# A change to a kernel

A Trainium2 kernel in raw Bass. Each change is traced through the code before it is run; then its result is given, and at the end why.

## The inputs

From the reference program:

~~~python
D_MODEL = 1024
BATCH = 1
SEQ = 256
DEPTH = 2
N_EVEN = (DEPTH + 1) // 2
N_ODD = DEPTH // 2
DIFF_HEADS = 4
DIFF_QK_DIM = 64
DIFF_V_DIM = 2 * DIFF_QK_DIM
ATTN_Q_BLOCK = 128
MOBA_HEADS = 4
MOBA_HEAD_DIM = 128
MOBA_BLOCK = 256
MOBA_TOPK = 3
MOBA_Q_CHUNK = 64
DIFF_QK_W = DIFF_HEADS * 2 * DIFF_QK_DIM
DIFF_V_W = DIFF_HEADS * DIFF_V_DIM
MOBA_W = MOBA_HEADS * MOBA_HEAD_DIM
HY_IN_W = 2 * DIFF_QK_W + DIFF_V_W + 3 * MOBA_W
HY_MIX_W = DIFF_V_W + MOBA_W
GLA_HEADS = 4
GLA_K_W = D_MODEL // 2
GLA_V_W = D_MODEL
GLA_DK = GLA_K_W // GLA_HEADS
GLA_DV = GLA_V_W // GLA_HEADS
GLA_GATE_RANK = 16
GLA_GATE_NORM = 16.0
GLA_CHUNK = 64
GLA_IN_W = 2 * GLA_K_W + 2 * GLA_V_W + GLA_GATE_RANK
D_FF = 4 * D_MODEL
ROPE_THETA = 10000.0
LN_EPS = 1e-5
RMS_EPS = 1e-5
DEEPNORM_ALPHA = (2 * DEPTH) ** 0.25
DEEPNORM_BETA = (8 * DEPTH) ** -0.25
N_MIXERS = 2
N_ATTN_LAYERS = (DEPTH + 1) // 2
N_POOL_LAYERS = DEPTH // 2
GRID_W = 64
EPS = 1e-6
HEAD_DIM = 64
N_KV_HEADS = 4
def setup_inputs(seed=0):
    out = dict(first_inputs(seed))
    for name, value in second_inputs(seed + 1).items():
        if name != "x":
            out[name + "_2"] = value
    return out
def setup_inputs(seed=0):
    import zlib
    import numpy as np
    out = dict(_drawn_inputs(seed))
    spreads = {}
    factors = {'diff_subln': 8.0,
     'gla_b_gate': 8.0,
     'gla_norm': 8.0,
     'attn_norm_2': 3.687,
     'attn_q_gain_2': 8.0,
     'attn_k_gain_2': 7.687,
     'xattn_norm_2': 7.551,
     'mem_norm_2': 5.282,
     'ffn_conv_b_2': 2.941}
    for name, (base, spread) in spreads.items():
        noise = np.random.default_rng([zlib.crc32(name.encode()), seed]).standard_normal(out[name].shape)
        drawn = base * np.exp(spread * noise) if base else spread * noise
        out[name] = jnp.asarray(drawn.astype(out[name].dtype))
    for name, factor in factors.items():
        out[name] = (out[name] * factor).astype(out[name].dtype)
    return out
~~~

## The kernel

This version passes the check below. Parts that the changes do not touch are left out, as marked.

~~~python
from contextlib import ExitStack
import numpy as np
import concourse.bass as bass
from concourse import mybir
from concourse.alu_op_type import AluOpType as ALU
ACT = mybir.ActivationFunctionType
AX = mybir.AxisListType.X
F32 = mybir.dt.float32
F32R = mybir.dt.float32r
BF16 = mybir.dt.bfloat16
U8 = mybir.dt.uint8
P = 128
D = 1024
T = 256
TT = T // P
# ... lines 16 to 25 left out
SLAB = 2048
RING = 4
RAWS = 2
LOOKAHEAD = 3
CH = 512
# ... lines 31 to 44 left out
A_NAT = 0
# ... lines 46 to 53 left out
class Stage:
    slabs = frees = readies = 0
    def __init__(self, n, evacs, readies=0):
        self.s0, self.f0, self.r0 = Stage.slabs, Stage.frees, Stage.readies
# ... lines 58 to 60 left out
def plan():
    Stage.slabs = Stage.frees = Stage.readies = 0
    st = {}
    st["hy_in"] = Stage(12, 12, 6)
    st["hy_out"] = Stage(4, 0, 2)
# ... lines 66 to 80 left out
PREPS = ["hy_in", "hy_out", "ffn0", "gla", "gla_out", "ffn1", "mem0", "qkv", "wo", "xq0", "xo0", "conv0", "mem1", "xq1", "xo1", "conv1"]
# ... lines 82 to 93 left out
def build(nc, d):
    st, S = plan()
    out = d["out"]
    with ExitStack() as ctx:
# ... lines 98 to 101 left out
        raw = sb("raw", [P, RAWS, SLAB])
        wh = sb("wh", [P, RING, SLAB], F32R)
        wl = sb("wl", [P, RING, SLAB], F32R)
# ... lines 105 to 136 left out
        ps = [ctx.enter_context(nc.psum_tensor(f"ps{i}", [P, CH], F32)) for i in range(8)]
# ... lines 138 to 145 left out
        def ar(col, *dims):
            n = int(np.prod(dims))
            v = arena[:, col:col + n]
            if len(dims) == 2:
                v = v.rearrange("p (a b) -> p a b", b=dims[1])
            elif len(dims) == 3:
                v = v.rearrange("p (a b c) -> p a b c", b=dims[1], c=dims[2])
            return v
# ... lines 154 to 179 left out
        raw_loaded = [sem(f"raw_loaded{i}") for i in range(RAWS)]
        wh_ready = sem("wh_ready")
        wl_ready = sem("wl_ready")
        slab_used = sem("slab_used")
        bank_free = sem("bank_free")
# ... lines 185 to 206 left out
        rope_done = sem("rope_done")
# ... lines 208 to 215 left out
        moba_free = sem("moba_free")
# ... lines 217 to 252 left out
        HY_PAIRS = []
        for t in range(TT):
            HY_PAIRS += [("diff", t, h) for h in range(4)] + [("moba", t, j) for j in range(2)]
        QK_PAIRS = [("gqa", t, j) for t in range(TT) for j in range(8)]
        XA_PAIRS = [("x", t, j) for t in range(TT) for j in range(2)]
        Q_HY, Q_QK = 0, len(HY_PAIRS)
        Q_XA = [Q_QK + len(QK_PAIRS), Q_QK + len(QK_PAIRS) + len(XA_PAIRS)]
        SCALE = {"diff": 64 ** -0.5, "moba": 128 ** -0.5, "gqa": 64 ** -0.5, "x": 256 ** -0.5}
        HY_FILLS = [(None, 0), (None, 2), ("diff", 0), ("diff", 2)] + [(None, b) for b in (8, 10, 12, 14)]
# ... lines 262 to 289 left out
        def _(sp):
            def load(s, src, view, i=None, step=0):
                if s >= RAWS:
                    sp.wait_ge(wl_ready, at(i, step, s - RAWS + 1))
                sp.dma_start(view(raw, s % RAWS), src).then_inc(raw_loaded[s % RAWS], 16)
            def kview(w):
                return w.rearrange("(k p) n -> p k n", p=P)
            def load_a(s, w, n0, i=None, step=0):
                for half in range(2):
                    load(s + half, kview(w)[:, 4 * half:4 * half + 4, bass.ds(n0, CH)], slab_a, i, step)
            def load_b(s, w, n0, i=None, step=0):
                load(s, kview(w)[:, :, bass.ds(n0, T)], slab_b, i, step)
            def load_dn(s, w, k0, i=None, step=0):
                load(s, kview(w)[:, bass.ds(k0, 2), :], slab_dn, i, step)
            def ffn(s0, w1, w2):
                load_b(s0, w1, 0)
                with sp.Fori(0, (SQ_GROUPS - 2) // 2) as i:
# ... lines 307 to 313 left out
            def conv(s0, w1, w2):
# ... lines 315 to 320 left out
                with sp.Fori(0, (CV_GROUPS - 1) // 4) as i:
# ... lines 322 to 327 left out
            for c, n0 in enumerate((0, 512, 1536, 2048, 1024, 2560)):
                load_a(st["hy_in"].s0 + 2 * c, d["hy_w_in"], n0)
            for c in range(2):
                load_a(st["hy_out"].s0 + 2 * c, d["hy_w_out"], c * CH)
# ... lines 332 to 361 left out
        def _(pool):
# ... lines 363 to 377 left out
                    step(nc.gpsimd.tensor_scalar(dst, src, scale, eps, ALU.mult, ALU.add))
                    nc.gpsimd.tensor_tensor(dst, dst, mhalf[:, 0:nh], ALU.pow).then_inc(rstd_ready, 1)
            def load_mem():
                nc.gpsimd.dma_start(mem, d["mem"][0].rearrange("(t p) d -> p t d", p=P)).then_inc(mem_loaded, 16)
            nc.gpsimd.memset(mhalf[:, :], -0.5).then_inc(pool_init, 1)
            nc.gpsimd.memset(zero_bf[:, :], 0.0).then_inc(pool_init, 1)
            nc.gpsimd.memset(one_row[:, :], 1.0).then_inc(pool_init, 1)
            def key_zeros(kind, js):
                for j in js:
                    ins = nc.gpsimd.memset(key_pairs(kind, j), 0.0)
                ins.then_inc(kz_ready, 1)
            key_zeros("diff", range(4))
            pool.wait_ge(raw_loaded[1], 16)
            small(lam_in[:, :, :], d["diff_lambda"].partition_broadcast(P))
            small(subln[:, :], d["diff_subln"].partition_broadcast(P))
            small(qkg[:, 0, :], d["attn_q_gain"].partition_broadcast(P))
            small(qkg[:, 1, :], d["attn_k_gain"].partition_broadcast(P))
            small(glag[:, :], d["gla_norm"].partition_broadcast(P))
            small(arena[:, HY_SQ:HY_SQ + 8 * P], d["c_levels"])
            for l in range(2):
                for a in range(4):
                    src = d["ffn_conv_w"][l, a] if a < 3 else d["ffn_conv_b"][l]
                    nc.gpsimd.dma_start(cw_rows[:, l, a, :], src.rearrange("(j f) -> j f", f=P)).then_inc(cw_loaded, 16)
# ... lines 401 to 406 stand in the diff
            pool.wait_ge(x_ready, x_count("mix0"))
            gain(4), gain(5)
            step(nc.gpsimd.memset(wup, 0.0))
            nc.gpsimd.dma_start(qk_hi[112:128, 0:512], d["gla_w_gate_up"]).then_inc(gla_small, 16)
            nc.gpsimd.dma_start(bgate, d["gla_b_gate"].unsqueeze(0)).then_inc(gla_small, 16)
            nc.gpsimd.memset(arena[:, GL_ATT:GL_ATT + 1024], 0.0).then_inc(pool_init, 1)
            norm("ln_ffn0", 1, 1.0 / D, EPS_LN)
            pool.wait_ge(x_ready, x_count("ffn0"))
            gain(6), gain(7)
            pool.wait_ge(b_copied, TT)
            for lv in range(1, len(LEVELS) + 2):
                s = (LEVELS + [P])[lv - 1]
                b2, e2 = two(ar(GL_B, 4, T), s), two(gE[:, lv % 2], s)
                mid = b2[:, :, 0, s - 1:s].to_broadcast([P, 4 * T // (2 * s), s])
                if lv >= 3:
                    pool.wait_ge(zlev_ready, lv - 2)
                ins = nc.gpsimd.tensor_tensor(e2[:, :, 0, :], mid, b2[:, :, 0, :], ALU.subtract)
                if s < P:
                    ins = nc.gpsimd.tensor_tensor(e2[:, :, 1, :], b2[:, :, 1, :], mid, ALU.subtract)
                ins.then_inc(d_ready, 1)
            norm("gla_heads", 4, 1.0 / 256, EPS_RMS1)
            pool.wait_ge(xn_ready, xn_count("gla_heads"))
            key_zeros("gqa", range(0, 8, 2))
# ... lines 430 to 464 left out
        def _(act):
# ... lines 466 to 470 left out
            def split(s, i=None, dstep=0):
                if s >= S:
                    return
                act.wait_ge(raw_loaded[s % RAWS], at(i, 16 * dstep // RAWS, 16 * (s // RAWS + 1)))
                if s >= RING:
                    act.wait_ge(slab_used, at(i, dstep, s - RING + 1))
                nc.scalar.activation(wh[:, s % RING, :], raw[:, s % RAWS, :], ACT.Copy).then_inc(wh_ready, 1)
# ... lines 478 to 483 left out
            def copy_a(stage, k, dst, i=None, nstep=0, base=0):
                s = stage.s0 + k[1]
                act.wait_ge(bank_ready, at(i, nstep, stage.r0 + k[0] + 1))
                nc.scalar.activation(dst(0), ps[base + 2 * (k[0] % 2)][:, :], ACT.Copy).then_inc(bank_free, 1)
                act.wait_ge(slab_used, at(i, 2 * nstep, s + 2))
                nc.scalar.activation(dst(1), ps[base + 2 * (k[0] % 2) + 1][:, :], ACT.Copy).then_inc(bank_free, 1)
            def copy_b(stage, j, dst, scale=1.0, base=0):
                act.wait_ge(slab_used, stage.s0 + j + 1)
                nc.scalar.activation(dst, bank2(base + j % 4), ACT.Copy, scale=scale).then_inc(bank_free, 1)
            def splits(stage, a, b):
                for j in range(a, b):
                    split(stage.s0 + j + LOOKAHEAD)
# ... lines 496 to 506 left out
            def blocks(base, fills, bank=4, fs=None):
                for f in fs or range(0, len(fills), 2):
                    kind, n = fills[f]
                    act.wait_ge(blk_T, base + f + 1)
                    if kind:
                        for a in range(2):
                            kp = key_pairs(kind, n + a * (2 if kind == "gqa" else 1))
                            for u in range(2):
                                hs = slice(64 * u, 64 * u + 64)
                                ins = nc.scalar.activation(kp[hs, u, :], bank2(bank + f % 4)[hs, a, :], ACT.Copy)
                    else:
                        ins = nc.scalar.activation(qk[:, n:n + 2, :], bank2(bank + f % 4), ACT.Copy)
                    ins.then_inc(blk_act, 1)
            def softmax(pairs, q0):
                def copy_pT(q):
                    kind, t, j = pairs[q - q0]
                    if kind != "diff":
                        return
                    w = width(kind, t)
                    act.wait_ge(pT_ready, q + 1)
                    if q >= 2:
                        act.wait_ge(pv_done, q - 1)
                    nc.scalar.activation(ar(HY_PT, 2, CH)[:, q % 2, 0:w], ps[ring(kind) + q % 2][:, 0:w], ACT.Copy).then_inc(wT_copied, 1)
                for q, (kind, t, j) in enumerate(pairs, q0):
                    w = width(kind, t)
                    pa, pt = pbuf(kind)
                    c = cols(kind, j)
                    act.wait_ge(nb_ready, q + 1)
                    if q >= 2:
                        act.wait_ge(pT_ready, q - 1)
                    for u in range(2):
                        ins = nc.scalar.activation(ar(pa, 2, 2, T)[:, q % 2, u, 0:w], bank2((q - q0) % ring(kind))[:, u, 0:w], ACT.Exp,
                                                   bias=nb[:, t, c + u:c + u + 1],
                                                   scale=qsc[:, t, 0, c + u:c + u + 1] if kind == "gqa" else SCALE[kind],
                                                   accum_out=rs[:, t, c + u:c + u + 1])
                    ins.then_inc(exp_done, 1)
                    if q > q0:
                        copy_pT(q - 1)
            def ffn(name, base):
# ... lines 546 to 548 left out
                def group(g, i=None):
                    up = s0 + 2 * g - 1 if g else s0
                    act.wait_ge(slab_used, at(i, 4, up + 1))
                    nc.scalar.activation(r[:, g % 2, :], ps[g % 2][:, :], ACT.Relu).then_inc(bank_free, 1)
                    act.wait_ge(hid_sq, at(i, 2, base + g + 1))
                    nc.scalar.activation(hh[:, g % 2, :, :].rearrange("p k t -> p (k t)"), h[:, g % 2, :], ACT.Copy).then_inc(hid_hi, 1)
                split(s0 + LOOKAHEAD)
                group(0)
                with act.Fori(0, (SQ_GROUPS - 2) // 2) as i:
                    for g in (1, 2):
                        split(s0 + 2 * g - 1 + LOOKAHEAD, i, 4)
                        split(s0 + 2 * g + LOOKAHEAD, i, 4)
# ... lines 561 to 565 left out
            def conv(name, l, base, cbase):
# ... lines 567 to 569 left out
                def mid(bank, dst, ft, i):
                    for a in range(2):
                        f = at(i, 8, ft + a)
                        ins = nc.scalar.activation(dst[:, a, :], bank2(bank)[:, a, :], ACT.Identity,
                                                   scale=cw[:, l, 1, bass.ds(f, 1)], bias=cw[:, l, 3, bass.ds(f, 1)])
                    ins.then_inc(conv_mid, 1)
                def group(g, i=None):
                    up = s0 + 3 * g - 1 if g else s0
                    if g:
                        split(up + LOOKAHEAD, i, 12)
                    act.wait_ge(slab_used, at(i, 12, up + 1))
                    mid(2 * (g % 2), cg[:, g % 2], 2 * g, i)
                    split(up + 1 + LOOKAHEAD if g else up + LOOKAHEAD, i, 12)
                    act.wait_ge(bank_free, at(i, 8, stage.f0 + 4 + 2 * g + 1))
                    nc.scalar.activation(sg[:, g % 2, :], cg[:, g % 2].rearrange("p a t -> p (a t)"), ACT.Silu).then_inc(gate_act, 1)
                    act.wait_ge(slab_used, at(i, 12, up + 2))
                    mid(2 * (g % 2) + 1, cv[:, g % 2], FT2 + 2 * g, i)
                    if g < CV_GROUPS - 1:
                        split(up + 2 + LOOKAHEAD if g else up + 1 + LOOKAHEAD, i, 12)
                    act.wait_ge(hid_sq, at(i, 4, base + g + 1))
                    nc.scalar.activation(hh[:, g % 2, :, :].rearrange("p k t -> p (k t)"), h[:, g % 2, :], ACT.Copy).then_inc(hid_hi, 1)
                group(0)
                n = (CV_GROUPS - 1) // 4
                with act.Fori(0, n) as i:
                    for g in range(1, 5):
                        group(g, i)
                for g in range(1 + 4 * n, CV_GROUPS):
                    group(g)
                splits(stage, 3 * CV_GROUPS - 2, 3 * CV_GROUPS)
            nc.scalar.dma_start(con[:, 0:C_ROPE_D], d["c_table"][:, 0:C_ROPE_D]).then_inc(con_loaded, 16)
            split(0)
            prep("hy_in")
# ... lines 602 to 617 stand in the diff
                nc.scalar.activation(ar(HY_SQ, TT, CH)[:, t, :], ps[out_bank("diff", t, 0)][:, :], ACT.Square).then_inc(sq_done, 1)
            splits(st["hy_out"], 0, 1)
            prep("hy_out")
            splits(st["hy_out"], 1, 3)
            prep("ffn0")
            splits(st["hy_out"], 3, 4)
            ffn("ffn0", 0)
            ln_squares(0)
            prep("gla")
            splits(st["ffn0"], 2 * SQ_GROUPS - 1, 2 * SQ_GROUPS)
            g = st["gla"]
            splits(g, 0, 1)
            act.wait_ge(slab_used, g.s0 + 1)
            nc.scalar.activation(hlow, bank2(2)[:, 1, :], ACT.Copy).then_inc(bank_free, 1)
            def qk_copy(j):
                splits(g, 1 + j, 2 + j)
                act.wait_ge(slab_used, g.s0 + 2 + j)
                nc.scalar.activation(qk[:, 2 * j:2 * j + 2, :], bank2((3 + j) % 4 if j < 3 else 2), ACT.Copy,
                                     scale=P ** -0.5 if j < 2 else 1.0).then_inc(bank_free, 1)
            qk_copy(0)
            for t in range(TT):
                act.wait_ge(z_ready, t + 1)
                step(nc.scalar.activation(gTmp[:, t, :], ps[4 + t][:, :], ACT.Abs))
# ... lines 641 to 657 left out
            for k in range(8):
# ... lines 659 to 661 left out
                if k % 2:
                    c = k // 2
                    copy_a(g, (c, 5 + 2 * c), lambda t: ar(A_NAT, TT, 2048)[:, t, c * CH:(c + 1) * CH])
            for t in range(TT):
                rv = ar(A_NAT, TT, 2048)[:, t, D:2 * D]
                act.wait_ge(bank_free, g.f0 + 4 + 5 + 8)
# ... lines 668 to 688 left out
            def mem_values(l, c, base):
                copy_a(st[f"mem{l}"], (c, 4 + 2 * c), lambda t: ar(XA_V, TT, D)[:, t, c * CH:(c + 1) * CH], base=base)
# ... lines 691 to 705 left out
            nat = ar(A_NAT, TT, 1536)
            for c, (h0, nh) in enumerate(QK_HEADS):
                splits(g, 2 * c, 2 * c + 2)
                copy_a(g, (c, 2 * c), lambda t: nat[:, t, QKV_COLS[c]:QKV_COLS[c] + CH], base=4)
                for t in range(TT):
                    e = 2 * c + t
                    act.wait_ge(bank_free, g.f0 + 4 + e + 1)
                    if e >= 2:
                        act.wait_ge(var_ready, norm_count("qk_k", 0) + e - 2)
                    nc.scalar.activation(ar(QK_SQ, 2, CH)[:, e % 2, 0:64 * nh], nat[:, t, 64 * h0:64 * (h0 + nh)], ACT.Square).then_inc(sq_done, 1)
                if c == 1:
                    blocks(8, QK_FILLS, 0, (0,))
            blocks(8, QK_FILLS, 0, (2, 4))
            splits(st["wo"], 0, 1)
            softmax(QK_PAIRS, Q_QK)
            prep("wo")
            splits_stats(st["wo"], "wo")
            for l in range(2):
# ... lines 724 to 731 left out
                softmax(XA_PAIRS, Q_XA[l])
# ... lines 733 to 759 left out
        def _(dve):
# ... lines 761 to 766 left out
            def split(s, i=None, dstep=0):
                if s >= S:
                    return
                dve.wait_ge(wh_ready, at(i, dstep, s + 1))
                nc.vector.tensor_tensor(wl[:, s % RING, :], raw[:, s % RAWS, :], wh[:, s % RING, :].bitcast(F32), ALU.subtract)\
                    .then_inc(wl_ready, 1)
            def splits(stage, a, b):
                for j in range(a, b):
                    split(stage.s0 + j + LOOKAHEAD)
            def prep(name, base=0, ts=range(TT)):
                for t in ts:
                    for half in range(2):
                        dve.wait_ge(xh_done, 4 * PREPS.index(name) + 2 * t + half + 1)
                        part = slice(4 * half, 4 * half + 4), slice(t * P, (t + 1) * P)
                        nc.vector.tensor_tensor(xl[:, part[0], part[1]], bank4(base + t + 2 * half), xh[:, part[0], part[1]].bitcast(F32),
                                                ALU.subtract).then_inc(bank_free, 1)
# ... lines 783 to 795 left out
            def ln_center(kind, l, t):
                gg = gain(f"ln_{kind}_g{l}")
                dve.wait_ge(var_ready, norm_count(f"ln_{kind}{l}", t))
                step(nc.vector.scalar_tensor_tensor(X[:, t, :], X[:, t, :], mv[:, t, 0:1], gg, ALU.subtract, ALU.mult))
# ... lines 800 to 864 left out
            def blocks(base, fills, bank=4, fs=None):
                for f in fs or range(1, len(fills), 2):
                    kind, n = fills[f]
                    dve.wait_ge(blk_T, base + f + 1)
                    if kind:
                        for a in range(2):
                            kp = key_pairs(kind, n + a * (2 if kind == "gqa" else 1))
                            for u in range(2):
                                hs = slice(64 * u, 64 * u + 64)
                                ins = nc.vector.tensor_copy(kp[hs, u, :], bank2(bank + f % 4)[hs, a, :])
                    else:
                        ins = nc.vector.tensor_copy(qk[:, n:n + 2, :], bank2(bank + f % 4))
                    ins.then_inc(blk_dve, 1)
            def softmax(pairs, q0, after):
                def post(q):
                    kind, t, j = pairs[q - q0]
                    w = width(kind, t)
                    if kind == "diff":
                        c = cols(kind, j)
                        p = ar(pbuf(kind)[0], 2, 2, T)[:, q % 2]
                        dve.wait_ge(exp_done, q + 1)
                        step(nc.vector.reciprocal(rr[:, t, c:c + 2], rs[:, t, c:c + 2]))
                        sync()
                        step(nc.vector.tensor_scalar(p[:, 1, 0:w], p[:, 1, 0:w], rr[:, t, c + 1:c + 2], lam[:, 2:3], ALU.mult, ALU.mult))
                        sync()
                        nc.vector.scalar_tensor_tensor(p[:, 0, 0:w], p[:, 0, 0:w], rr[:, t, c:c + 1], p[:, 1, 0:w],
                                                       ALU.mult, ALU.subtract).then_inc(diff_w, 1)
                    else:
                        dve.wait_ge(pT_ready, q + 1)
                        if q >= 2:
                            dve.wait_ge(pv_done, q - 1)
                        nc.vector.tensor_copy(ar(pbuf(kind)[1], 2, CH)[:, q % 2, 0:2 * w], ps[ring(kind) + q % 2][:, 0:2 * w]).then_inc(pT_copied, 1)
                for q, (kind, t, j) in enumerate(pairs, q0):
                    w = width(kind, t)
                    c = cols(kind, j)
                    dve.wait_ge(scores_ready, q + 1)
                    step(nc.vector.tensor_reduce(mx[:, t, c:c + 2], bank2((q - q0) % ring(kind))[:, :, 0:w], AX, ALU.max))
                    sync()
                    if kind == "gqa":
                        ins = nc.vector.tensor_tensor(nb[:, t, c:c + 2], mx[:, t, c:c + 2], qsc[:, t, 1, c:c + 2], ALU.mult)
                    else:
                        ins = nc.vector.tensor_scalar(nb[:, t, c:c + 2], mx[:, t, c:c + 2], -SCALE[kind], None, ALU.mult)
                    ins.then_inc(nb_ready, 1)
                    if q > q0:
                        post(q - 1)
                    if q >= q0 + 3:
                        after(q - q0 - 3)
                post(q0 + len(pairs) - 1)
                for k in range(len(pairs) - 3, len(pairs)):
                    after(k)
# ... lines 915 to 928 left out
            def ffn(name, base):
# ... lines 930 to 932 left out
                def group(g, i=None):
                    dve.wait_ge(bank_free, at(i, 2, stage.f0 + 4 + g + 1))
                    nc.vector.tensor_tensor(h[:, g % 2, :], r[:, g % 2, :], r[:, g % 2, :], ALU.mult).then_inc(hid_sq, 1)
                    dve.wait_ge(hid_hi, at(i, 2, base + g + 1))
                    nc.vector.tensor_tensor(hl[:, g % 2, :, :].rearrange("p k t -> p (k t)"), h[:, g % 2, :],
                                            hh[:, g % 2, :, :].rearrange("p k t -> p (k t)").bitcast(F32), ALU.subtract).then_inc(hid_lo, 1)
                split(s0 + LOOKAHEAD)
                group(0)
                with dve.Fori(0, (SQ_GROUPS - 2) // 2) as i:
                    for g in (1, 2):
                        split(s0 + 2 * g - 1 + LOOKAHEAD, i, 4)
                        split(s0 + 2 * g + LOOKAHEAD, i, 4)
# ... lines 945 to 949 left out
            def conv(name, l, base, cbase):
# ... lines 951 to 953 left out
                def taps(bank, dst, ft, e, i):
                    dve.wait_ge(conv_mid, at(i, 8, cbase + e + 1))
                    for a in range(2):
                        ins = nc.vector.scalar_tensor_tensor(dst[:, a, 1:T], bank2(bank)[:, a, 0:T - 1], cw[:, l, 0, bass.ds(at(i, 8, ft + a), 1)],
# ... lines 958 to 960 left out
                    for a in range(2):
                        ins = nc.vector.scalar_tensor_tensor(dst[:, a, 0:T - 1], bank2(bank)[:, a, 1:T], cw[:, l, 2, bass.ds(at(i, 8, ft + a), 1)],
                                                             dst[:, a, 0:T - 1], ALU.mult, ALU.add)
                    ins.then_inc(bank_free, 1)
                def group(g, i=None):
                    up = s0 + 3 * g - 1 if g else s0
                    if g:
                        split(up + LOOKAHEAD, i, 12)
                    taps(2 * (g % 2), cg[:, g % 2], 2 * g, 2 * g, i)
                    split(up + 1 + LOOKAHEAD if g else up + LOOKAHEAD, i, 12)
                    taps(2 * (g % 2) + 1, cv[:, g % 2], FT2 + 2 * g, 2 * g + 1, i)
                    dve.wait_ge(gate_act, at(i, 4, CV_GROUPS * l + g + 1))
                    dve.wait_ge(bank_free, at(i, 8, stage.f0 + 4 + 2 * g + 2))
                    nc.vector.tensor_tensor(h[:, g % 2, :], sg[:, g % 2, :], cv[:, g % 2].rearrange("p a t -> p (a t)"), ALU.mult).then_inc(hid_sq, 1)
                    if g < CV_GROUPS - 1:
                        split(up + 2 + LOOKAHEAD if g else up + 1 + LOOKAHEAD, i, 12)
                    dve.wait_ge(hid_hi, at(i, 4, base + g + 1))
                    nc.vector.tensor_tensor(hl[:, g % 2, :, :].rearrange("p k t -> p (k t)"), h[:, g % 2, :],
                                            hh[:, g % 2, :, :].rearrange("p k t -> p (k t)").bitcast(F32), ALU.subtract).then_inc(hid_lo, 1)
                group(0)
                n = (CV_GROUPS - 1) // 4
                with dve.Fori(0, n) as i:
# ... lines 983 to 988 left out
            prep("hy_in")
            split(1), split(2)
            g = st["hy_in"]
            nat = ar(A_NAT, TT, 3072)
# ... lines 993 to 995 left out
            pairs4 = lam_in[:, :, :].rearrange("p (a b) w -> p a b w", b=2)
            step(nc.vector.tensor_tensor(pairs4[:, :, 0, :], pairs4[:, :, 0, :], pairs4[:, :, 1, :], ALU.mult))
            sync()
            nc.vector.tensor_reduce(lam[:, 2:4], pairs4[:, :, 0, :], AX, ALU.add).then_inc(lam_sum, 1)
            dve.wait_ge(con_loaded, 16)
            nc.vector.tensor_copy(maskbf, cmask).then_inc(maskbf_ready, 1)
            nc.vector.tensor_copy(identbf, ident).then_inc(maskbf_ready, 1)
            dve.wait_ge(rope_loaded, 16)
            for k in range(2):
                gk = qkg[:, k, :]
                step(nc.vector.tensor_tensor(ropeg[:, 2 * k, :, :], rope_x[0], gk.unsqueeze(1).to_broadcast([P, TT, 64]), ALU.mult))
                for a in range(2):
                    def half(v, b):
                        return v.rearrange("p t (x b h) -> p (t x) b h", b=2, h=16)[:, :, b, :]
                    gs = gk.rearrange("p (x b h) -> p x b h", b=2, h=16)[:, :, 1 - a, :]
                    for t in range(TT):
                        so = ropeg[:, 2 * k + 1, t, :].rearrange("p (x b h) -> p x b h", b=2, h=16)[:, :, a, :]
                        si = rope_x[1][:, t, :].rearrange("p (x b h) -> p x b h", b=2, h=16)[:, :, a, :]
                        step(nc.vector.tensor_tensor(so, si, gs, ALU.mult))
            step(nc.vector.tensor_scalar(subln[:, :], subln[:, :], 1.0 - LAMBDA_INIT, None, ALU.mult))
            splits(g, 4, 6)
            dve.wait_ge(bank_free, g.f0 + 4 + 4)
# ... lines 1018 to 1044 stand in the diff
                    .then_inc(var_ready, 1)
            for t in range(TT):
                if t:
                    moba_out(t)
                dve.wait_ge(rstd_ready, t + 1)
                dst = xn[:, t, 0:CH].rearrange("p (h w) -> p h w", w=P)
                step(nc.vector.tensor_tensor(dst, bank4(out_bank("diff", t, 0)), rstd[:, t, 0:4].unsqueeze(2).to_broadcast([P, 4, P]), ALU.mult))
                sync()
# ... lines 1053 to 1058 stand in the diff
            splits(st["hy_out"], 3, 4)
            ffn("ffn0", 0)
            ln_ffn(0, 0)
            prep("gla")
            splits(st["ffn0"], 2 * SQ_GROUPS - 1, 2 * SQ_GROUPS)
            g = st["gla"]
            splits(g, 0, 2)
            gg = ar(GL_G, TT, CH)
            for t in range(TT):
                dve.wait_ge(ln_done, t + 1)
                nc.vector.scalar_tensor_tensor(gg[:, t, :], ps[4 + t][:, :], 0.0, gTmp[:, t, :], ALU.min, ALU.subtract).then_inc(g_ready, 1)
            splits(g, 2, 5)
            att = ar(GL_ATT, TT, 4, P)
            dve.wait_ge(pool_init, 4)
            def decayed(lv):
                s = (LEVELS + [P])[lv - 1]
                z2, e2 = two(ar(GL_Z, 2, 4, T)[:, lv % 2], s), two(gE[:, lv % 2], s)
                q2, k2 = two(qk[:, 0:4, :], s), two(qk[:, 4:8, :], s)
                dve.wait_ge(e_ready, lv)
                if lv >= 3:
                    dve.wait_ge(lv_ready, 2 * (lv - 2) + 2)
                nc.vector.tensor_tensor(z2[:, :, 0, :], k2[:, :, 0, :], e2[:, :, 0, :], ALU.mult)
                nc.vector.tensor_tensor(z2[:, :, 1, :], q2[:, :, 1, :], e2[:, :, 1, :], ALU.mult).then_inc(zlev_ready, 1)
# ... lines 1082 to 1094 left out
            for t in range(TT):
                rv = ar(A_NAT, TT, 2048)[:, t, D:2 * D].rearrange("p (h w) -> p h w", w=T)
# ... lines 1097 to 1102 left out
            for t in range(TT):
# ... lines 1104 to 1109 left out
                nc.vector.tensor_tensor(xn[:, t, :], xn[:, t, :], ar(A_NAT, TT, 2048)[:, t, D:2 * D], ALU.mult).then_inc(xn_ready, 1)
# ... lines 1111 to 1125 left out
            nat = ar(A_NAT, TT, 1536)
# ... lines 1127 to 1131 left out
            def axial(c, t):
                h0, nh = QK_HEADS[c]
                k = 2 if c == 0 else 0
                x = nat[:, t, 64 * h0:64 * (h0 + nh)]
# ... lines 1136 to 1151 left out
            for t in range(TT):
                x3 = nat[:, t, D:D + 256].rearrange("p (h w) -> p h w", w=64)
# ... lines 1154 to 1161 left out
                ins.then_inc(rope_done, 1)
            for c in (1, 2):
                splits(g, 2 * c, 2 * c + 2)
                for t in range(TT):
                    dve.wait_ge(bank_free, g.f0 + 4 + 2 * c + t + 1)
                    dve.wait_ge(rope_done, 4 + 2 * (c - 1) + t + 1)
                    x, tmp = axial(c, t)
                    nc.vector.tensor_tensor(x, x, tmp, ALU.add).then_inc(rope_done, 1)
                if c == 1:
                    blocks(8, QK_FILLS, 0, (1,))
                for t in range(TT):
                    head_sums(c, t)
            blocks(8, QK_FILLS, 0, (3, 5))
# ... lines 1175 to 1185 left out
            softmax(QK_PAIRS, Q_QK, lambda k: qk_heads(0) if k == 7 else None)
# ... lines 1187 to 1191 left out
            for l in range(2):
# ... lines 1193 to 1204 left out
                softmax(XA_PAIRS, Q_XA[l], lambda k: None)
# ... lines 1206 to 1242 left out
        def _(pe):
            def slab(s, i=None, step=0):
                pe.wait_ge(wl_ready, at(i, step, s + 1))
            def prep(src, w, v, base=0, warm=0, ts=range(TT)):
                for t in ts:
                    if t:
                        stay_warm(warm, 4)
# ... lines 1250 to 1255 left out
            def stay_warm(n, bank):
                for _ in range(n):
                    nc.tensor.matmul(ps[bank][:, :], zero_bf[:, 0:P], zero_bf[:, :], start=True, stop=True)
            def chunk_a(stage, c, j, i=None, cstep=0, free=None, base=0, between=None):
                for half in range(2):
                    s = stage.s0 + j + half
                    slab(s, i, 2 * cstep)
                    wa, wb = slab_a(wh, s % RING), slab_a(wl, s % RING)
                    for t in range(TT):
                        if half == 0:
                            pe.wait_ge(bank_free, at(i, 2 * cstep, (stage.f0 if free is None else free) + 2 * c + t + 1))
                        if free is None and c == 0:
                            pe.wait_ge(bank_free, stage.f0 + (4 if half else 2 * t + 1))
# ... lines 1269 to 1280 left out
            def project_out(stage, src, w, v):
                for t in range(TT):
                    ts = slice(t * P, (t + 1) * P)
                    prep(src, w, v, ts=(t,))
                    for c in range(2):
                        for half in range(2):
                            s = stage.s0 + 2 * c + half
                            slab(s)
                            if c == 0:
                                pe.wait_ge(bank_free, stage.f0 + 2 * t + half + 1)
                            wa, wb = slab_a(wh, s % RING), slab_a(wl, s % RING)
# ... lines 1292 to 1301 left out
            def slab_up(s, bank, tiles=(0, 1), i=None, step=0, stage=None):
                slab(s, i, step)
                wa, wb = slab_b(wh, s % RING), slab_b(wl, s % RING)
                for a in tiles:
                    o = bank2(bank)[:, a, :]
                    cs = slice(a * P, (a + 1) * P)
                    for kt in range(KT):
                        if stage and a == tiles[0] and kt % 4 == 0:
                            pe.wait_ge(bank_free, stage.f0 + 3 + kt // 4)
# ... lines 1311 to 1317 left out
            def down_part(s, par, t, c, last=False):
                wa, wb = slab_dn(wh, s % RING), slab_dn(wl, s % RING)
# ... lines 1320 to 1334 left out
            def ffn(name, base):
                stage = st[name]
                s0 = stage.s0
                def up(g, i=None):
                    pe.wait_ge(bank_free, at(i, 2, stage.f0 + g + 3))
# ... lines 1340 to 1345 left out
                with pe.Fori(0, (SQ_GROUPS - 2) // 2) as i:
# ... lines 1347 to 1364 left out
            def conv(name, base):
                stage = st[name]
                s0 = stage.s0
                def up(g, i=None):
                    s = s0 + 3 * g - 1 if g else s0
                    for a in range(2):
                        pe.wait_ge(bank_free, at(i, 8, stage.f0 + 2 * g + a + 1))
                        slab_up(s + a, 2 * (g % 2) + a, i=i, step=12, stage=None if g or a else stage)
                def down(g, i=None, last=False):
                    pe.wait_ge(hid_lo, at(i, 4, base + g + 1))
                    slab_down(s0 + 3 * g + 4 if not last else s0 + 3 * g + 2, g % 2, i, 12, last)
                open_down()
                up(0)
                n = (CV_GROUPS - 1) // 4
                with pe.Fori(0, n) as i:
                    for g in range(1, 5):
                        up(g, i)
                        down(g - 1, i)
                for g in range(1 + 4 * n, CV_GROUPS):
                    up(g)
                    down(g - 1)
                down(CV_GROUPS - 1, last=True)
            def blocks(base, fills, src, w, v, warm=0, warm_at=0, bank=4, fs=None):
                ea = (base + 1) // 2
# ... lines 1389 to 1395 stand in the diff
                    if f >= 4:
                        pe.wait_ge(blk_act if f % 2 == 0 else blk_dve, ea + (f - 4) // 2 + 1)
                    for a in range(2):
                        for t in range(TT):
                            ins = nc.tensor.transpose(bank2(bank + f % 4)[:, a, t * P:(t + 1) * P], src(2 * f + a, t), ident)
                    ins.then_inc(blk_T, 1)
                if fs[-1] == len(fills) - 1:
                    pe.wait_ge(blk_act, ea + (len(fills) + 1) // 2)
                    pe.wait_ge(blk_dve, ea + len(fills) // 2)
            def scores(q, bank, kind, t, j):
                w = width(kind, t)
                if kind == "x" and t == 0:
                    pe.wait_ge(bank_free, st[f"xq{Q_XA.index(q - j)}"].f0 + 4 + 2 * (j + 1))
                ts = slice(t * P, (t + 1) * P)
                both = bank2(bank)[:, :, 0:w]
                if kind in ("diff", "moba"):
                    nc.tensor.matmul(bank2(bank)[:, :, ts], identbf, maskbf.unsqueeze(1).to_broadcast([P, 2, P]), start=True, stop=False, skip_group_check=True)
                if kind == "diff":
                    ins = nc.tensor.matmul(both, qk[:, j, ts], key_pairs(kind, j)[:, :, 0:w], start=False, stop=True, skip_group_check=True)
                elif kind == "gqa":
                    ins = nc.tensor.matmul(both, qk[:, j, ts], key_pairs(kind, j), start=True, stop=True)
                else:
                    for u in range(2):
                        o = bank2(bank)[:, u, 0:w]
# ... lines 1420 to 1441 left out
            def values(q, kind, t, j, v):
# ... lines 1443 to 1447 left out
                if kind == "moba" and t:
                    pe.wait_ge(moba_free, 1)
                if kind == "gqa" and t and j >= 4:
                    pe.wait_ge(xn_ready, xn_count("qk_heads", 0))
                bank = ps[out_bank(kind, t, j)]
                for u in range(1 if kind == "diff" else 2):
                    h = j if kind == "diff" else 2 * j + u
                    if kind == "diff":
                        o, vc, vw = bank[:, j * P:(j + 1) * P], 2048 + j * P, P
                    elif kind == "moba":
                        o, vc, vw = bank[:, h * P:(h + 1) * P], 2560 + h * P, P
                    elif kind == "gqa":
                        o, vc, vw = bank[:, (h % 8) * 64:(h % 8 + 1) * 64], 1280 + (h // 4) * 64, 64
                    else:
                        o, vc, vw = bank[:, u * T:(u + 1) * T], h * T, T
# ... lines 1463 to 1473 left out
                        scores(q0 + a, a % n, *pairs[a])
                    probs_T(q0 + k, *pair)
                    if k:
                        values(q0 + k - 1, *pairs[k - 1], v)
                values(q0 + len(pairs) - 1, *pairs[-1], v)
            def x_at(name):
                return lambda t: x_count(name, t)
            def xn_at(name):
                return lambda t: xn_count(name, t)
            pe.wait_ge(pool_init, 2)
            stay_warm(14, 4)
            pe.wait_ge(con_loaded, 16)
            prep(X, x_loaded, lambda t: 16)
            stay_warm(14, 4)
            with pe.Fori(0, 3) as i:
                for c in range(2):
                    chunk_a(st["hy_in"], c, 2 * c, i, 2)
            pe.wait_ge(cw_loaded, 16 * 8)
            for l in range(2):
                for a in range(4):
                    c = (4 * l + a) * 2 * FT2
                    ins = nc.tensor.transpose(ps[7][:, c:c + 2 * FT2], cw_rows[:, l, a, :], con[0:2 * FT2, C_IDENT:C_IDENT + 2 * FT2])
            ins.then_inc(cw_T, 1)
# ... lines 1497 to 1503 stand in the diff
            prep(X, x_ready, x_at("mix0"), warm=14)
            ffn("ffn0", 0)
            stay_warm(10, 0)
            prep(X, x_ready, x_at("ffn0"), warm=10)
            g = st["gla"]
            slab_up(g.s0, 2, tiles=(1,), stage=g)
            slab_up(g.s0 + 1, 3)
            pe.wait_ge(gla_small, 32)
            pe.wait_ge(pool_init, 3)
            pe.wait_ge(bank_free, g.f0 + 5)
            for t in range(TT):
                nc.tensor.matmul(ps[4 + t][:, :], one_row[:, :], bgate, start=True, stop=False)
                nc.tensor.matmul(ps[4 + t][:, :], hlow[:, t * P:(t + 1) * P], wup, start=False, stop=True).then_inc(z_ready, 1)
            slab_up(g.s0 + 2, 0)
            slab_up(g.s0 + 3, 1)
            for t in range(TT):
                pe.wait_ge(g_ready, t + 1)
                for h in range(4):
                    ins = nc.tensor.matmul(bank4(6 + t)[:, h, :], ar(GL_G, TT, CH)[:, t, h * P:(h + 1) * P], tri, start=True, stop=True)
                ins.then_inc(b_ready, 1)
            slab_up(g.s0 + 4, 2)
            def level(lv):
# ... lines 1526 to 1528 left out
                if lv == 0:
                    pe.wait_ge(bank_free, g.f0 + 9)
# ... lines 1531 to 1546 left out
            pe.wait_ge(bank_free, g.f0 + 8)
            for c in range(4):
                chunk_a(g, c, 5 + 2 * c, free=g.f0 + 5, between=lambda half: level(2 * c + half))
            level(8)
            vv = ar(A_NAT, TT, 2048)
            att = ar(GL_ATT, TT, 4, P)
            pe.wait_ge(bank_free, g.f0 + 4 + 5 + 8)
# ... lines 1554 to 1562 left out
            stay_warm(18, 4)
            project_out(st["gla_out"], xn, xn_ready, xn_at("gla_heads"))
            prep(X, x_ready, x_at("mix1"), warm=14)
# ... lines 1566 to 1571 left out
            def mem_values(l, base):
                for c in range(2):
                    chunk_a(st[f"mem{l}"], c, 4 + 2 * c, free=st[f"mem{l}"].f0 + 4, base=base)
# ... lines 1575 to 1577 left out
            pe.wait_ge(bank_free, st["mem0"].f0 + 10)
            stay_warm(16, 0)
            nat = ar(A_NAT, TT, 1536)
            def qk_blocks(fs, warm=0):
                blocks(8, QK_FILLS, lambda b, t: kd[:, t, b * P:(b + 1) * P] if b < 4 else nat[:, t, (b - 4) * P:(b - 3) * P],
                       rope_done, lambda f: 4 + 2 * (f // 2 + 1), warm=warm, warm_at=4, bank=0, fs=fs)
# ... lines 1584 to 1588 left out
            qk_blocks(range(2, 6), warm=12)
            attention(QK_PAIRS, Q_QK, nat)
            project_out(st["wo"], xn, xn_ready, xn_at("qk_heads"))
            for l in range(2):
                g = st[f"xq{l}"]
                prep(xn, xn_ready, xn_at(f"xattn{l}"), warm=0 if l else 14)
# ... lines 1595 to 1598 left out
                prep(xn, xn_ready, xn_at(f"ffn{l}"), warm=14)
                conv(f"conv{l}", 2 * SQ_GROUPS + CV_GROUPS * l)
                if l == 0:
# ... lines 1602 to 1614 left out
                    pe.wait_ge(bank_free, st["mem1"].f0 + 8)
# ... lines 1616 to 1687 left out
~~~

## The check

Each version is built for the chip and then run in the instruction-level simulator with its race detector on. The run must end, and the outputs must be finite and agree with the reference within bounds. A version can fail by a data race, a semaphore race, a deadlock, NaN or inf, wrong values, a read of memory that it has not written, or a refusal by the build. The simulator fills memory that was never written with NaN and refuses most reads of bytes that still belong to an earlier tile. The race detector takes semaphore waits and drains, with what follows from them, as order. Queue order serves between TensorE's matmuls and transposes, except in the row-tile case below; on another engine it does not order a compute instruction's write after an earlier compute instruction's read, whatever the distance. It also counts as data races, when nothing orders them, two engines on one PSUM bank and 32-partition quadrant, reads included; two matmuls from different row tiles of one tiling mode into one bank and quadrant; and two Pool instructions in which different Q7 cores both read or both write the same 16 partitions, the cores being counted from each operand's start partition. A wait on an engine's compute instruction covers its earlier compute instructions. Most reads of SBUF or PSUM bytes last written under another tensor's name are refused, padding included.

## Change 1, to the kernel above

~~~diff
--- before.py
+++ after.py
@@ -401,6 +401,10 @@
             pool.wait_ge(rope_done, 4)
             for k in range(4):
                 gain(k)
+            k = st["hy_out"].s0 + LOOKAHEAD - 1
+            pool.wait_ge(wh_ready, k + 1)
+            pool.wait_ge(wl_ready, k)
+            nc.gpsimd.tensor_tensor(wl[:, k % RING, :], raw[:, k % RAWS, :], wh[:, k % RING, :].bitcast(F32), ALU.subtract).then_inc(wl_ready, 1)
             pool.wait_ge(pool_init, 3)
             norm("hy_heads", 4, 1.0 / 128, EPS_RMS1)
             norm("ln_mix0", 1, 1.0, EPS_LN, ln=True)
@@ -602,16 +606,21 @@
             split(1), split(2)
             nc.scalar.dma_start(con[:, C_ROPE_D:C_ALL], d["c_table"][:, C_ROPE_D:C_ALL]).then_inc(rope_loaded, 16)
             g = st["hy_in"]
-            with act.Fori(0, 3) as i:
+            nat = ar(A_NAT, TT, 3072)
+            with act.Fori(0, 2) as i:
                 for c in range(2):
                     split(g.s0 + 2 * c + LOOKAHEAD, i, 4)
                     split(g.s0 + 2 * c + 1 + LOOKAHEAD, i, 4)
-                    copy_a(g, (c, 2 * c), lambda t: ar(A_NAT, TT, 3072)[:, t, bass.ds(i * 1024 + c * CH, CH)], i, 2)
+                    copy_a(g, (c, 2 * c), lambda t: nat[:, t, bass.ds(i * 1024 + c * CH, CH)], i, 2)
+            for c in (4, 5):
+                splits(g, 2 * c, min(2 * c + 2, 11))
+                copy_a(g, (c, 2 * c), lambda t: nat[:, t, c * CH:(c + 1) * CH])
             act.wait_ge(cw_T, 1)
             nc.scalar.activation(cw[:, :, :, :].rearrange("p l a j -> p (l a j)"), ps[7][:, 0:16 * FT2], ACT.Copy).then_inc(cw_done, 1)
             act.wait_ge(lam_sum, 1)
             nc.scalar.activation(lam[:, 0:2], lam[:, 2:4], ACT.Exp).then_inc(lam_exp, 1)
             blocks(0, HY_FILLS)
+            splits(g, 11, 12)
             softmax(HY_PAIRS, Q_HY)
             for t in range(TT):
                 act.wait_ge(pv_done, Q_HY + 6 * t + 4)
@@ -1018,27 +1027,24 @@
             for t in range(TT):
                 rope(nat[:, t, 0:1024], xn[:, 0, :], 16, 32, rope_d[0][:, t, :], rope_d[1][:, t, :]).then_inc(rope_done, 1)
                 dve.wait_ge(rope_done, t + 1)
-            splits(g, 6, 10)
+            splits(g, 6, 8)
             dve.wait_ge(bank_free, g.f0 + 4 + 8)
             for t in range(TT):
                 rope(nat[:, t, 1024:2048], xn[:, 0, :], 8, 64, rope_m[0][:, t, :], rope_m[1][:, t, :]).then_inc(rope_done, 1)
                 dve.wait_ge(rope_done, 2 + t + 1)
+                splits(g, 8 + t, 9 + t)
+            splits(g, 10, 11)
+            blocks(0, HY_FILLS)
             dve.wait_ge(lam_exp, 1)
             step(nc.vector.tensor_tensor(lam[:, 2:3], lam[:, 0:1], lam[:, 1:2], ALU.subtract))
             sync()
             step(nc.vector.tensor_scalar(lam[:, 2:3], lam[:, 2:3], LAMBDA_INIT, None, ALU.add))
-            blocks(0, HY_FILLS)
             def moba_out(t):
                 dve.wait_ge(pv_done, Q_HY + 6 * t + 6)
                 step(nc.vector.reciprocal(rr[:, t, 8:12], rs[:, t, 8:12]))
                 sync()
                 return heads_out(xn[:, t, CH:D], ps[out_bank("moba", t, 0)][:, :], 8, 4, P, t)
-            def beside_hy(k):
-                if k in (0, 2):
-                    splits(st["hy_in"], 10 + k // 2, 11 + k // 2)
-                if k == 5:
-                    moba_out(0).then_inc(moba_free, 1)
-            softmax(HY_PAIRS, Q_HY, beside_hy)
+            softmax(HY_PAIRS, Q_HY, lambda k: moba_out(0).then_inc(moba_free, 1) if k == 5 else None)
             for t in range(TT):
                 dve.wait_ge(sq_done, t + 1)
                 nc.vector.tensor_reduce(var[:, t, 0:4], ar(HY_SQ, TT, CH)[:, t, :].rearrange("p (h w) -> p h w", w=P), AX, ALU.add)\
@@ -1053,6 +1059,7 @@
                 nc.vector.tensor_tensor(dst, dst, subln[:, :].unsqueeze(1).to_broadcast([P, 4, P]), ALU.mult).then_inc(xn_ready, 1)
                 prep("hy_out", ts=(t,))
                 if t == 0:
+                    dve.wait_ge(wl_ready, st["hy_out"].s0 + LOOKAHEAD)
                     splits(st["hy_out"], 0, 1)
             ln_mix(0, st["hy_out"])
             prep("ffn0")
@@ -1389,7 +1396,7 @@
                 fs = fs or range(len(fills))
                 for f in fs:
                     if f == warm_at:
-                        stay_warm(warm, 3 if bank == 4 else 7)
+                        stay_warm(warm, 0 if bank else 7)
                     pe.wait_ge(w, v(f))
                     if base == 0 and f == 3:
                         pe.wait_ge(cw_done, 1)
@@ -1497,7 +1504,8 @@
             nat = ar(A_NAT, TT, 3072)
             pe.wait_ge(kz_ready, 1)
             pe.wait_ge(maskbf_ready, 2)
-            blocks(0, HY_FILLS, lambda b, t: nat[:, t, b * P:(b + 1) * P], rope_done, lambda f: 2 if f < 4 else 4, warm=12, warm_at=4)
+            pe.wait_ge(bank_free, st["hy_in"].f0 + 4 + 9)
+            blocks(0, HY_FILLS, lambda b, t: nat[:, t, b * P:(b + 1) * P], rope_done, lambda f: 2 if f < 4 else 4, warm=6, warm_at=3)
             attention(HY_PAIRS, Q_HY, nat)
             stay_warm(6, 0)
             project_out(st["hy_out"], xn, xn_ready, xn_at("hy_heads"))
~~~

### Trace

1. Hunks in order.
- Pool: after the four gains it subtracts one slab into `wl`; `k = 12 + 3 - 1 = 14`, `wl`/`wh` slot 2, `raw` slot 0, with waits on `wh_ready` and `wl_ready` and one `wl_ready` increment.
- ACT: `Fori(0, 3)` becomes two trips plus a static `c = 4, 5`; slab 14's split moves behind `blocks`.
- DVE: splits of slabs 9 to 13 are rearranged, `blocks` moves before the `lam` arithmetic, and `beside_hy` becomes a lambda.
- DVE: a wait on `wl_ready` is added before `splits(st["hy_out"], 0, 1)`.
- PE: `stay_warm` in `blocks` targets bank 0 instead of 3 when `bank` is 4.
- PE: a wait on `bank_free` is added, and the HY call uses `warm=6, warm_at=3`.

2. Is each slab split exactly once on ACT? `split(0)`, `split(1), split(2)` come first. Trip 0 gives 3,4,5,6 and trip 1 gives 7,8,9,10. For c=4, `splits(g, 8, 10)` gives 11,12. For c=5, `splits(g, 10, 11)` gives 13. After `blocks`, `splits(g, 11, 12)` gives 14. `splits(st["hy_out"], 0, 1)` then gives 15. The sequence is complete and increasing, so `wh_ready` value n still names slab n-1.

3. Do the static copies match the old third trip? The old i=2 had `bank_ready` at 4+c+1, banks 2c and 2c+1, columns 2048+512c. The new c=4 waits `bank_ready` 5, reads `ps[0]`, waits `slab_used` 10, reads `ps[1]`, and writes column 2048. c=5 waits 6 and 12, reads banks 2 and 3, and writes column 2560. They are identical.

4. Coverage of `wl`. On DVE, `splits(g, 4, 6)` is 7,8 and `splits(g, 6, 8)` is 9,10. Within the rope loop, t=0 gives 11 and t=1 gives 12. `splits(g, 10, 11)` gives 13. Pool makes 14, and DVE resumes at 15. The lines for slabs 3 to 6 are left out and unchanged. DVE thus brings `wl_ready` to 14, Pool to 15, and DVE's next to 16.

5. Can the two incrementing engines race on `wl_ready`? Pool has `pool.wait_ge(wl_ready, k)`, that is 14, which only DVE's slab 13 completes. DVE's following increment sits behind `dve.wait_ge(wl_ready, st["hy_out"].s0 + LOOKAHEAD)`, 15, which only Pool can complete. Every value therefore has one maker. Lower waits by SP and PE need DVE increments only.

6. Are Pool's operands safe? `wh_ready` 15 covers ACT's copy of slab 14, which itself waited for the `raw_loaded[0]` value 128. Slot 2 of `wl` last held slab 10. ACT's split 14 waited `slab_used` 11, so PE's reads of it are finished, and Pool inherits that order. DVE's earlier write of slot 2 lies below `wl_ready` 14. PE reads slab 14 after `wl_ready` 15. SP loads slab 16 over `raw[0]` after `wl_ready` 15, hence after Pool's read. ACT rewrites `wh` slot 2 for slab 18 after `slab_used` 15, which PE reaches only after Pool. SP's load of slab 15 needs 14 and goes to `raw[1]`, whose reader was slab 13. All accesses are ordered.

7. Is the instruction legal on Pool? It has two SBUF inputs and an SBUF output, all 128 partitions from start 0, with no PSUM operand. The Trainium skill's GPSIMD Engine Reference describes `tensor_tensor` there, slower than VectorE, each core on its own 16 partitions. The dtypes are those of DVE's split. Nothing depends on an earlier Pool instruction's output, so the warning about consecutive Pool instructions is not met.

8. Deadlock around the ring? Slab 11: SP's load needs `wl_ready` 10 (slab 9), which DVE makes before waiting `bank_free` 12. Slab 9 and 10 need ACT trip 1, whose copies for c=2 need `slab_used` 6, satisfied from `wl_ready` 6. ACT's split 10 needs `slab_used` 7 and raw slab 10, loaded after `wl_ready` 9. DVE has slabs 7,8 split before its `bank_free` 8 wait. Slab 13 on ACT needs its load, after `wl_ready` 12 (slab 11). DVE makes that after the first moba rope, which needs only `bank_free` 12, the copies of c=0..3. ACT issues slab 11's split before any c=4 copy. PE's slab 11 needs `wl_ready` 12, also met. The last copies then finish.

9. Does moving `blocks` close a cycle? PE's f=3 waits `cw_done`, and ACT gives that after the copies, needing `cw_T` from PE earlier in its queue. ACT then needs `lam_sum`, which DVE gave long before. DVE's `blocks` waits `blk_T` only. Its later `lam_exp` wait is met by ACT before ACT's own `blocks`. ACT's split 14 needs a load after `wl_ready` 13 (slab 12), made before DVE's `blocks`. Pool needs that split and DVE's slab 13, neither of which needs Pool's later norms. No cycle appears.

10. Is DVE data ordering lost by the move? The last rope is followed by `dve.wait_ge(rope_done, 2 + t + 1)`, which covers earlier DVE writes and reads. The `lam` result is written through `step`, and `softmax` runs `step(...)`, `sync()` before `post` reads `lam[:, 2:3]`. The write of `lam[:, 2:3]` follows `lam_exp`, hence ACT's read of `lam[:, 2:4]`. The lambda still raises `moba_free` once, at k=5, which values for t=1 await.

11. Does warming bank 0 collide? `bank_free` gets 4 from `prep`, then one per copy. Value 13 is the ninth copy, c=4, t=0, reading `ps[0]`. The added wait `st["hy_in"].f0 + 4 + 9` is exactly that. Bank 0's next accessor is `scores`, later in the PE queue, with consumers waiting `scores_ready`. Bank 1 may still be read by ACT, but warming does not touch it. The transposes use banks 4 to 7, and bank 7 at f=3 still waits `cw_done`. The PSUM page of the Trainium skill makes collisions a matter of bank and quadrant, and these are different banks. `blocks` ends on `blk_act`, after all copies, so banks 1 to 3 stay safe for `attention`.

12. Other callers: QK uses `bank=0`, still warming bank 7. A hidden caller with another bank is not printed. The new local `nat` on ACT is rebound later before its QKV use, and copy lambdas are evaluated at once.

13. Forecast: the riskiest new access is Pool's write of `wl` slot 2 between DVE's splits. It is closed by `pool.wait_ge(wl_ready, k)`, `pool.wait_ge(wh_ready, k + 1)` and DVE's wait for 15. The PSUM warming is closed by the wait for 13. A pass is expected.

Verdict before the run: it passes the check (chance of passing: 88 in 100).

### Result

The version passed the check.

## Why change 1 passed

A near version failed with a data race:

~~~text
PsumBankConflict: PSUM bank conflict (core 0): PE WRITE(ps3) and the earlier Activation READ(ps3) both use PSUM bank 3, partitions 0-31, and nothing orders them: the earlier instruction is Activation instruction #32 and engine PE is only synchronized with Activation instructions through #26.
Prior Instruction I-937 : ACT Activation wait:S[slab_used]>=12 out=[dt.float32@arena_set+5632:[[9728, 128], [1, 512]]] in=[dt.float32@ps3_set:[[512, 128], [1, 512]], 0, 1, 0] func=ActivationFunctionType.Copy  update:S[bank_free]++1
[cut]
~~~

From that version to this one:

~~~diff
--- before.py
+++ after.py
@@ -1397,5 +1397,5 @@
                 for f in fs:
                     if f == warm_at:
-                        stay_warm(warm, 3 if bank == 4 else 7)
+                        stay_warm(warm, 0 if bank else 7)
                     pe.wait_ge(w, v(f))
                     if base == 0 and f == 3:
@@ -1505,4 +1505,5 @@
             pe.wait_ge(kz_ready, 1)
             pe.wait_ge(maskbf_ready, 2)
+            pe.wait_ge(bank_free, st["hy_in"].f0 + 4 + 9)
             blocks(0, HY_FILLS, lambda b, t: nat[:, t, b * P:(b + 1) * P], rope_done, lambda f: 2 if f < 4 else 4, warm=6, warm_at=3)
             attention(HY_PAIRS, Q_HY, nat)
~~~

PE's warm-up matmuls inside `blocks` are the weakest place. The change sets `warm_at=3`, and in the loop `stay_warm` comes before `pe.wait_ge(cw_done, 1)`. The original kernel warmed at f=4. By then PE had passed the f=3 wait on `cw_done`, which ACT raises after all its HY copies.

The near version warmed bank 3 at f=3. `rope_done` 2 needs only `bank_free` 8, so it says nothing about the copies for c=4 and c=5. The message names ACT's read of `ps3` with `slab_used>=12`. That is the second copy of c=5: bank 2·(5 % 2) + 1 = 3, wait 10 + 2 = 12. It is instruction #32, while PE was synchronized only through #26.

This version warms bank 0. Its last HY copy is c=4, t=0, the ninth. With four increments from the HY prep, that copy raises `bank_free` to 4 + 9 = 13. `pe.wait_ge(bank_free, st["hy_in"].f0 + 4 + 9)` orders it before the warm-up. ACT may still be reading banks 1 to 3, which the warm-up leaves alone.

The deciding rule is in the message and the PSUM page: unordered accesses by two engines to one bank and quadrant conflict.

The trace in hindsight. The forecast was right. Step 11 decided it: the ninth copy reads `ps[0]` and brings `bank_free` to 13, and the later bank readers lie outside the warm-up. It did not spell out that warming at f=3 now precedes `cw_done`, which is why the added wait matters. Step 4 left slabs 3 to 6 to lines not printed, and step 12 could not exclude a hidden caller with another bank. The simulator pass settles both doubts for the checker, along with the Pool split's ordering in steps 5 and 6 and the absence of a cycle in steps 8 and 9. How the chip behaves was not run.

To carry over. When PSUM warm-up matmuls move earlier in a PE loop, check which semaphore wait they now precede, then count the increments up to the last other-engine read of the bank they write.
